# A change to a kernel

A Trainium2 kernel in raw Bass. Each change is traced through the code before it is run; then its result is given, and at the end why.

## The inputs

From the reference program:

~~~python
D_MODEL = 1024
BATCH = 1
SEQ = 256
DEPTH = 1
DEC_BATCH = 8
DEC_SEQ = 1
PAST_LEN = 2048
PAGE_SIZE = 128
N_META = 16
N_HEADS = 8
Q_RANK = 256
KV_RANK = 256
NOPE_DIM = 64
ROPE_DIM = 32
QK_DIM = NOPE_DIM + ROPE_DIM
V_DIM = D_MODEL // N_HEADS
ROPE_BASE = 10000.0
ATTN_SCALE = 1.0 / math.sqrt(QK_DIM)
POOL_WIDTH = D_MODEL // 2
POOL_WINDOWS = (2, 4, 8, 16)
N_POOL_GROUPS = len(POOL_WINDOWS)
POOL_GROUP = POOL_WIDTH // N_POOL_GROUPS
POOL_OUT_GROUP = D_MODEL // N_POOL_GROUPS
POOL_HIST = max(POOL_WINDOWS) - 1
N_EXPERTS = 32
TOP_K = 4
D_FF = D_MODEL
SWIGLU_LIMIT = 7.0
SWIGLU_ALPHA = 1.702
MOE_BLOCK = 128
Q_BLOCK = 128
EPS = 1e-6
IN_COLS = Q_RANK + KV_RANK + ROPE_DIM + POOL_WIDTH + 2 * D_MODEL
kernel_name = 'mla_pool_moe_hybrid_step'
~~~

The reference program's inputs, by name, type and shape:

~~~text
x_prompt: float32 [1, 256, 1024]
x_sample: float32 [8, 1, 1024]
cache_ckv: float32 [1, 160, 128, 256]
cache_krope: float32 [1, 160, 128, 32]
state_pool: float32 [1, 8, 15, 512]
page_table: int32 [8, 16]
meta_tokens: float32 [16, 1024]
norm1_g: float32 [1, 1024]
w_in: float32 [1, 1024, 3104]
q_norm_g: float32 [1, 256]
w_uq: float32 [1, 256, 768]
kv_norm_g: float32 [1, 256]
w_uk: float32 [1, 8, 64, 256]
w_uv: float32 [1, 8, 256, 128]
w_pool: float32 [1, 4, 128, 256]
pool_scale: float32 [1, 1024]
w_out: float32 [1, 1024, 1024]
norm2_g: float32 [1, 1024]
w_router: float32 [1, 1024, 32]
b_router: float32 [1, 32]
w_gate_up: float32 [1, 32, 1024, 2048]
b_gate_up: float32 [1, 32, 2048]
w_down: float32 [1, 32, 1024, 1024]
b_down: float32 [1, 32, 1024]
final_norm_g: float32 [1024]
~~~

## The kernel

This version passes the check below. Parts that the changes do not touch are left out, as marked.

~~~python
from contextlib import ExitStack
import concourse.bass as bass
from concourse import mybir
F32 = mybir.dt.float32
I32 = mybir.dt.int32
U32 = mybir.dt.uint32
ALU = mybir.AluOpType
ACT = mybir.ActivationFunctionType
AX = mybir.AxisListType
P = 128
D = 1024
KD = D // P
SEQ, META, NB = 256, 16, 8
LP = META + SEQ
T = LP + NB
ROWS = (P, P, T - 2 * P)
NT = len(ROWS)
LAST = LP - 2 * P
# ... lines 19 to 23 left out
QK = NO + R
PW = 512
G = 4
HIST = 15
# ... lines 28 to 33 stand in the diff
LIMIT, ALPHA = 7.0, 1.702
QKV = 2 * C + R
SLOT = 4096
NSLOT = 6
NEG = -1.0e30
CONST = {}
# ... lines 40 to 47 left out
def build(nc, a, o):
    with ExitStack() as ctx:
        def sem(name):
            return ctx.enter_context(nc.semaphore(name))
        arena = ctx.enter_context(nc.sbuf_tensor("arena", [P, 53200], F32))
        ps = ctx.enter_context(nc.psum_tensor("ps", [P, 8, 512], F32))
        top = [0]
        def at(start, n):
            return arena[:, start:start + n]
        def take(n):
            start = top[0]
            top[0] += n
            assert top[0] <= 53200, top[0]
            return start
        ring0 = take(NSLOT * SLOT)
        slot = [at(ring0 + SLOT * c, SLOT) for c in range(NSLOT)]
# ... lines 64 to 78 left out
        o_part = at(ring0 + 5 * SLOT, NB * C).rearrange("p (b c) -> p b c", b=NB)
        w_p = slot[5].rearrange("p (k n) -> p k n", k=KD)
        x = at(take(NT * D), NT * D).rearrange("p (t d) -> p t d", t=NT)
        start = take(NT * D)
# ... lines 83 to 89 stand in the diff
        zsq = at(zsq0, 4 * T).rearrange("p (k t) -> p k t", k=4)
        mT = at(start, KD * T).rearrange("p (k t) -> p k t", k=KD)
        start = take(CT * H * NO)
        norm2_g = at(start, D)
# ... lines 94 to 96 left out
        w_rt = at(start, KD * NE).rearrange("p (k e) -> p k e", k=KD)
        b_rt = at(start + KD * NE, NE)
# ... lines 99 to 105 left out
        const = {k: at(con0 + s, n) for k, (s, n) in CONST.items()}
# ... lines 107 to 109 left out
        small = at(take(64), 64)
# ... lines 111 to 132 left out
        probs0 = take(2 * 512)
        probs = at(probs0, 2 * 512).rearrange("p (u k) -> p u k", u=2)
        probsT0 = take(2 * 512)
        probsT = at(probsT0, 2 * 512).rearrange("p (u k) -> p u k", u=2)
        sig0 = take(2 * T + 16)
        sig = at(sig0, 2 * T).rearrange("p (k t) -> p k t", k=2)
        pool_a = at(probs0, LP)
        pool_b = at(probs0 + 512, LP)
        sp_rows = at(probsT0, PW)[0:NB * HIST, :]
        p_rows = at(zsq0, PW)[0:HIST, :]
# ... lines 143 to 170 stand in the diff
        in_x, in_const, in_vec, in_g2 = sem("in_x"), sem("in_const"), sem("in_vec"), sem("in_g2")
        in_qkv = [sem("in_qkv_a"), sem("in_qkv_b")]
        in_uq, in_uk, in_uv, in_pool, in_p, in_hist, in_pt = (
            sem(n) for n in ("in_uq", "in_uk", "in_uv", "in_pool", "in_p", "in_hist", "in_pt"))
        in_gab = [sem(f"in_gab{j}") for j in range(4)]
        in_wo = [sem("in_wo0"), sem("in_wo1")]
        in_router, in_final = sem("in_router"), sem("in_final")
        in_cache = [sem("in_cache0"), sem("in_cache1")]
        in_chunk = [sem(f"in_chunk{c}") for c in range(NSLOT)]
        in_bias = sem("in_bias")
        out_small, out_y = sem("out_small"), sem("out_y")
        ones_ready, kr_weights, uq_weights, zeros_ready, idx_ready = (
            sem(n) for n in ("ones_ready", "kr_weights", "uq_weights", "zeros_ready", "idx_ready"))
        idx_copied = sem("idx_copied")
        dve_step, act_step, pool_step = sem("dve_step"), sem("act_step"), sem("pool_step")
        sumsq, meansq, root, xn_ready = sem("sumsq"), sem("meansq"), sem("root"), sem("xn_ready")
        pe_vec, vec_ready, pe_hT, hT_act, hT_dve = (
            sem(n) for n in ("pe_vec", "vec_ready", "pe_hT", "hT_act", "hT_dve"))
        pe_z, zsq_ready, z_copied, kr_rot = (sem(n) for n in ("pe_z", "zsq_ready", "z_copied", "kr_rot"))
        pe_stat, r_ready, c_ready = sem("pe_stat"), sem("r_ready"), sem("c_ready")
# ... lines 191 to 195 left out
        pe_q, q_ready, pe_v, v_ready = sem("pe_q"), sem("q_ready"), sem("pe_v"), sem("v_ready")
        pe_cout, cout_ready, pe_prow, prow_ready = (
            sem(n) for n in ("pe_cout", "cout_ready", "pe_prow", "prow_ready"))
        pe_ql, ql_ready = sem("pe_ql"), sem("ql_ready")
        pe_kt, kt_act, kt_dve, q_batch, s_done, s_max, e_ready = (
            sem(n) for n in ("pe_kt", "kt_act", "kt_dve", "q_batch", "s_done", "s_max", "e_ready"))
        pe_pt, pt_ready, pv_done, o_ready = (sem(n) for n in ("pe_pt", "pt_ready", "pv_done", "o_ready"))
        merge_in, pe_merge, merge_act = sem("merge_in"), sem("pe_merge"), sem("merge_act")
        pe_k, k_ready, pe_s, s_masked, p_exp, p_norm = (
            sem(n) for n in ("pe_k", "k_ready", "pe_s", "s_masked", "p_exp", "p_norm"))
        pe_pT, pT_ready, pe_a, a_merged = (sem(n) for n in ("pe_pT", "pT_ready", "pe_a", "a_merged"))
        pe_gab, gab_exp, sig_ready, pe_y, y_merged = (
            sem(n) for n in ("pe_gab", "gab_exp", "sig_ready", "pe_y", "y_merged"))
        s2_masked, p2_exp, p2_norm, pe_p2T, p2T_ready, pe_a2, a2_merged = (
            sem(n) for n in ("s2_masked", "p2_exp", "p2_norm", "pe_p2T", "p2T_ready", "pe_a2", "a2_merged"))
        pe_wo, x_mid = sem("pe_wo"), sem("x_mid")
        h2_ready, pe_h2T, h2T_act, h2T_dve = (sem(n) for n in ("h2_ready", "pe_h2T", "h2T_act", "h2T_dve"))
        pe_logit, top_ready, e_top, sel_ready, pe_rank, rank_ready, most_ready = (
            sem(n) for n in ("pe_logit", "top_ready", "e_top", "sel_ready", "pe_rank", "rank_ready", "most_ready"))
        slot_free = [sem(f"slot_free{c}") for c in range(NSLOT)]
# ... lines 216 to 225 stand in the diff
        cache_c_rows = a["cache_ckv"].rearrange("l n (q i) c -> (l n q) (i c)", i=4)
# ... lines 227 to 234 stand in the diff
            sp.dma_start(x[META:P, 0, :], a["x_prompt"][0, 0:P - META, :]).then_inc(in_x, 16)
            sp.dma_start(x[:, 1, :], a["x_prompt"][0, P - META:2 * P - META, :]).then_inc(in_x, 16)
            sp.wait_ge(x_zero, 1)
# ... lines 238 to 248 left out
            sp.dma_start(o["pool_s"][0, :, 0:HIST - 1, :], a["state_pool"][0, :, 1:HIST, :]).then_inc(out_small, 16)
# ... lines 250 to 261 left out
            for n in range(2):
                if n == 1:
                    sp.wait_ge(pe_merge, 3)
                sp.dma_start(slot[4 + n].rearrange("p (k n) -> p k n", k=KD),
                             a["w_out"][0].rearrange("(k p) n -> p k n", p=P)[:, :, 512 * n:512 * n + 512]
                             ).then_inc(in_wo[n], 16)
            sp.wait_ge(pe_merge, 4)
            sp.dma_start(w_rt, a["w_router"][0].rearrange("(k p) e -> p k e", p=P)).then_inc(in_router, 16)
# ... lines 270 to 300 stand in the diff
            sp.dma_start(o["y_s"][:, 0, :], h2[LAST:LAST + NB, 2, :]).then_inc(out_y, 16)
            sp.wait_ge(out_y, 64)
        @block.gpsimd
        def _(pool):
            made = [0]
            def link(ins):
                made[0] += 1
                ins.then_inc(pool_step, 1)
                pool.wait_ge(pool_step, made[0])
# ... lines 310 to 372 left out
        def _(pe):
            mm = nc.tensor.matmul
# ... lines 375 to 400 left out
            for k in range(CT):
                bank = 3 if k == 0 else 4
# ... lines 403 to 426 left out
            for g in range(G):
                bank = (6, 7, 6, 7)[g]
# ... lines 429 to 438 left out
            for h in range(H):
                bank = 1 + h % 4
# ... lines 441 to 465 left out
            for t in range(NT):
                rows = ROWS[t] if t < 2 else LAST
# ... lines 468 to 478 left out
            for t in range(NT):
                bank = 5 + t
# ... lines 481 to 569 left out
            for h in range(H):
# ... lines 571 to 616 left out
                mm(ps[:, 3, 0:2 * P], vals[:, 0, P * h:P * h + P], ET[:, 0:2 * P], start=True, stop=False,
                   skip_group_check=True)
                mm(ps[:, 3, P:2 * P], vals[:, 1, P * h:P * h + P], ET[:, 2 * P:3 * P], start=False, stop=True,
                   skip_group_check=True).then_inc(pe_a, 1)
                if h % 4 == 3:
# ... lines 622 to 629 left out
                    for hh in range(4):
                        for kb in range(3):
                            n = P if kb < 2 else LAST
                            m = mm(ps[:, 7, LAST * hh:LAST * hh + LAST],
# ... lines 634 to 636 left out
                if h % 2:
                    pe.wait_ge(gab_exp, h + 1)
                    pe.sem_inc(slot_free[h // 2], 1)
# ... lines 640 to 671 stand in the diff
                    mm(ps[:, 5, NE * t:NE * t + NE], const["before"] if s == t else ones, sel[:, s, :],
                       start=(s == 0), stop=(s == t))
# ... lines 674 to 751 stand in the diff
        def _(act):
            def copy(out, in_):
                return act.activation(out, in_, ACT.Copy)
# ... lines 755 to 763 left out
            copy(vecT, ps[:, 7, 0:VECS]).then_inc(vec_ready, 1)
            act.wait_ge(vec_ready, 1)
            for k in range(0, KD, 2):
                act.wait_ge(pe_hT, k + 1)
                act.activation(hT[:, k, :], ps[:, k % 4, 0:T], ACT.Copy, scale=vecT[:, k:k + 1]).then_inc(hT_act, 1)
            for j in range(4):
                act.wait_ge(z_copied, j + 1)
                act.activation(zsq[:, j, :], zT[:, j, :], ACT.Square).then_inc(zsq_ready, 1)
# ... lines 772 to 788 left out
            for j in range(6):
                act.wait_ge(pe_v, j + 1)
                rows = P if j < 4 else LAST
# ... lines 792 to 810 left out
            def exponents(u, b):
                act.wait_ge(s_max, 2 * b + 2)
                act.activation(probs[:, u, :], ps[:, 6, :], ACT.Exp, bias=small[:, 12 + u:13 + u], scale=SCALE,
                               accum_out=small[:, 14 + u:15 + u]).then_inc(e_ready, 1)
# ... lines 815 to 831 left out
            act.activation(at(merge0 + 320, P)[0:NB, :], at(merge0 + 192, P)[0:NB, :], ACT.Exp,
                           scale=SCALE).then_inc(merge_act, 1)
            act.activation(at(merge0 + 904, 32)[0:NB, 0:H], at(merge0 + 896, 8)[0:NB, :], ACT.Exp,
                           scale=SCALE).then_inc(merge_act, 1)
            for h in range(H):
# ... lines 837 to 840 left out
                for j, (lo, hi) in enumerate(((0, P), (P, 3 * P))):
                    e = probs[:, h % 2, lo:hi]
                    act.activation(e, e, ACT.Exp, bias=small[:, 20 + j:21 + j], scale=SCALE,
                                   accum_out=small[:, 24 + j:25 + j]).then_inc(p_exp, 1)
                if h % 4 == 3:
                    act.wait_ge(s2_masked, h // 4 + 1)
                    act.activation(probs_last, probs_last, ACT.Exp, bias=small[:, 28:29], scale=SCALE,
                                   accum_out=small[:, 30:31]).then_inc(p2_exp, 1)
# ... lines 849 to 851 left out
                act.activation(sig[:, :, :], ps[:, 4:6, 0:T], ACT.Exp, scale=-1.0).then_inc(gab_exp, 1)
                if h + 1 < H:
                    act.wait_ge(pe_k, h + 2)
                    copy(kT[0:NO, (h + 1) % 2, :], ps[0:NO, 0, 0:LP]).then_inc(k_ready, 1)
                act.wait_ge(pe_pT, h + 1)
                copy(probsT[:, h % 2, 0:3 * P], ps[:, 2, 0:3 * P]).then_inc(pT_ready, 1)
                if h % 4 == 3:
                    g = h // 4
                    act.wait_ge(pe_p2T, g + 1)
                    copy(probs2T[:, g, 0:2, :], ps[:, 2, 0:2 * P].rearrange("p (k q) -> p k q", k=2)
                         ).then_inc(p2T_ready, 1)
# ... lines 863 to 902 stand in the diff
            steps = [0]
            def link(ins):
                steps[0] += 1
                ins.then_inc(dve_step, 1)
                dve.wait_ge(dve_step, steps[0])
            def row_scale(n0):
# ... lines 909 to 915 stand in the diff
            dve.wait_ge(in_pt, 16)
            dve.wait_ge(in_const, 16)
            for g in range(4):
                q = slice(32 * g, 32 * g + 32)
                dve.tensor_scalar(idx[q, :], pt[q, g::4], 32.0, const["mod32"][q, :], ALU.mult, ALU.add
# ... lines 921 to 927 left out
            for k in range(1, KD, 2):
                dve.wait_ge(pe_hT, k + 1)
                dve.tensor_scalar(hT[:, k, :], ps[:, k % 4, 0:T], vecT[:, k:k + 1], None, ALU.mult).then_inc(hT_dve, 1)
# ... lines 931 to 1067 left out
            for h in range(H):
# ... lines 1069 to 1084 left out
                if h % 4 == 3:
# ... lines 1086 to 1092 left out
                    dve.tensor_scalar(probs_last, probs_last, small[:, 31:32], None, ALU.mult).then_inc(p2_norm, 1)
# ... lines 1094 to 1107 left out
                if h % 4 == 3:
                    g = h // 4
                    last = small2.rearrange("p (h t) -> p h t", h=4)
                    dve.wait_ge(pe_a2, g + 1)
                    link(dve.tensor_tensor(last, ps[:, 7, 0:4 * LAST].rearrange("p (h t) -> p h t", h=4),
# ... lines 1113 to 1142 stand in the diff
            fourth = top8[:, :, 3:4].to_broadcast([P, NT, NE])
            dve.tensor_tensor(rt[:, 0, :, :], lg, best, ALU.subtract).then_inc(top_ready, 1)
            link(dve.tensor_tensor(rt[:, 2, :, :], lg, fourth, ALU.is_gt))
            link(dve.tensor_tensor(rt[:, 3, :, :], lg, fourth, ALU.is_equal))
            left = small[:, 36:36 + NT]
            link(dve.tensor_reduce(left, rt[:, 2, :, :], AX.X, ALU.add))
# ... lines 1149 to 1167 left out
            pr = ps[:, 5, 0:NT * NE].rearrange("p (t e) -> p t e", t=NT)
            link(dve.scalar_tensor_tensor(out=rank[:, :, 0:NE], in0=pr, scalar=1.0, in1=sel, op0=ALU.add,
                                          op1=ALU.mult))
            dve.tensor_scalar(rank[:, :, 0:NE], rank[:, :, 0:NE], -1.0, None, ALU.add).then_inc(rank_ready, 1)
# ... lines 1172 to 1219 stand in the diff
            for t in range(NT):
                n = ROWS[t]
                dve.scalar_tensor_tensor(out=h2[0:n, t, :], in0=x[0:n, t, :], scalar=small[0:n, 16 + t:17 + t],
                                         in1=final_g[0:n, :], op0=ALU.mult, op1=ALU.mult).then_inc(y_final, 1)
INS = ("x_prompt", "x_sample", "cache_ckv", "cache_krope", "state_pool", "page_table", "meta_tokens", "norm1_g",
       "w_in", "q_norm_g", "w_uq", "kv_norm_g", "w_uk", "w_uv", "w_pool", "pool_scale", "w_out", "norm2_g",
       "w_router", "b_router", "w_gate_up", "b_gate_up", "w_down", "b_down", "final_norm_g")
# ... lines 1227 to 1272 left out
~~~

## The check

Each version is built for the chip and then run in the instruction-level simulator with its race detector on. The run must end, and the outputs must be finite and agree with the reference within bounds. A version can fail by a data race, a semaphore race, a deadlock, NaN or inf, wrong values, a read of memory that it has not written, or a refusal by the build. The simulator fills memory that was never written with NaN and refuses most reads of bytes that still belong to an earlier tile.

## Change 1, to the kernel above

~~~diff
--- before.py
+++ after.py
@@ -28,6 +28,7 @@
 PAGES, PAGE, PAST = 16, 128, 2048
 NE = 32
 SL = 64
+NP = NE // 2
 PASSES = -(-T // SL)
 SCALE = (NO + R) ** -0.5
 EPS = 1e-6
@@ -83,7 +84,8 @@
         xn = at(start, NT * D).rearrange("p (t d) -> p t d", t=NT)
         vals = xn
         h2 = xn
-        hT = at(take(KD * T), KD * T).rearrange("p (k t) -> p k t", k=KD)
+        hT0 = take(KD * T)
+        hT = at(hT0, KD * T).rearrange("p (k t) -> p k t", k=KD)
         start = take(KD * T)
         zT = at(start, 4 * T).rearrange("p (k t) -> p k t", k=4)
         zsq0 = start + 4 * T
@@ -143,28 +145,28 @@
         s_rows = at(zsq0 + PW, PW)[0:NB, :]
         probs_last = kr_cs[:, 0:LP]
         merge0 = probs0
+        y_short = at(probs0, 512)
+        sq_mid = at(probsT0, D)
         top_front = top[0]
         top[0] = overlay
         lg = at(take(NT * NE), NT * NE).rearrange("p (t e) -> p t e", t=NT)
         top8 = at(take(NT * 8), NT * 8).rearrange("p (t e) -> p t e", t=NT)
         rt = at(take(4 * NT * NE), 4 * NT * NE).rearrange("p (n t e) -> p n t e", n=4, t=NT)
         sel = at(take(NT * NE), NT * NE).rearrange("p (t e) -> p t e", t=NT)
-        rank = at(take(NT * (NE + 1)), NT * (NE + 1)).rearrange("p (t e) -> p t e", t=NT)
-        gates = at(take(NT * (NE + 1)), NT * (NE + 1)).rearrange("p (t e) -> p t e", t=NT)
+        rank = at(take(NT * (NE + 2)), NT * (NE + 2)).rearrange("p (t e) -> p t e", t=NT)
+        gates = at(take(NT * (NE + 2)), NT * (NE + 2)).rearrange("p (t e) -> p t e", t=NT)
         most = at(take(2), 2)
         most_i = at(take(2), 2).bitcast(I32)
-        pick = at(take(NT * SL), NT * SL).rearrange("p (t s) -> p t s", t=NT)
-        pickg = at(take(NT * 2 * SL), NT * 2 * SL).rearrange("p (t u s) -> p t u s", t=NT, u=2)
+        pick = at(take(NT * P), NT * P).rearrange("p (t u s) -> p t u s", t=NT, u=2)
+        pickg = at(take(NT * P), NT * P).rearrange("p (t u s) -> p t u s", t=NT, u=2)
         pickT = at(take(NT * P), NT * P).rearrange("p (t n) -> p t n", t=NT)
-        xg = at(take(KD * SL), KD * SL).rearrange("p (k s) -> p k s", k=KD)
-        gate = at(take(512), 512)
-        sgm = at(take(512), 512)
-        up = at(take(512), 512)
-        upg = at(take(512), 512)
-        hid = at(take(512), 512)
-        hidT = at(take(512), 512).rearrange("p (j n) -> p j n", j=4)
-        ye = at(take(512), 512)
-        bias = at(take(3 * 512), 3 * 512)[0:2, :].rearrange("p (g n) -> p g n", g=3)
+        xg = at(take(KD * P), KD * P).rearrange("p (k s) -> p k s", k=KD)
+        y_last = at(take(512), 512)[0:64, :]
+        bias = at(take(3 * D), 3 * D)[0:2, :]
+        assert 4 * D <= 2 * KD * T
+        gate, sgm, up = (at(hT0 + D * j, D) for j in range(3))
+        hidT = at(hT0 + 3 * D, D).rearrange("p (j n) -> p j n", j=KD)
+        hid, ye = up, gate
         top[0] = max(top[0], top_front)
         ident = const["ident"]
         half = const["half"][0:2, :]
@@ -216,10 +218,11 @@
         x_zero, out_pool, sum_kept = sem("x_zero"), sem("out_pool"), sem("sum_kept")
         pick_ready, pickg_ready, pe_gather, xg_ready = (
             sem(n) for n in ("pick_ready", "pickg_ready", "pe_gather", "xg_ready"))
-        pe_gu, gate_ready, up_ready, upg_ready, sgm_ready, hid_ready = (
-            sem(n) for n in ("pe_gu", "gate_ready", "up_ready", "upg_ready", "sgm_ready", "hid_ready"))
-        pe_pick, pickT_ready, pe_hidT, hidT_ready, pe_down, ye_ready = (
-            sem(n) for n in ("pe_pick", "pickT_ready", "pe_hidT", "hidT_ready", "pe_down", "ye_ready"))
+        pe_gu, gate_ready, up_ready, sgm_ready, hid_ready = (
+            sem(n) for n in ("pe_gu", "gate_ready", "up_ready", "sgm_ready", "hid_ready"))
+        pe_pick, pickT_ready, pe_hidT, hidT_act, hidT_dve, pe_down, ye_ready = (
+            sem(n) for n in ("pe_pick", "pickT_ready", "pe_hidT", "hidT_act", "hidT_dve", "pe_down", "ye_ready"))
+        short_out = sem("short_out")
         pe_comb, y_added, y_final = sem("pe_comb"), sem("y_added"), sem("y_final")
         block = ctx.enter_context(nc.Block())
         win = a["w_in"].rearrange("l (k p) n -> p (l k) n", p=P)
@@ -227,8 +230,6 @@
         cache_r_rows = a["cache_krope"].rearrange("l n (q i) c -> (l n q) (i c)", i=4)
         gu_rows = a["w_gate_up"].rearrange("l e (k p) n -> p (l e k) n", p=P)
         dn_rows = a["w_down"].rearrange("l e (k p) n -> p (l e k) n", p=P)
-        bgu_rows = a["b_gate_up"].rearrange("l e (g u n) -> u (l e) g n", g=2, u=2)
-        bdn_rows = a["b_down"].rearrange("l e (u n) -> u (l e) n", u=2)
         @block.sync
         def _(sp):
             sp.dma_start(x[0:META, 0, :], a["meta_tokens"]).then_inc(in_x, 16)
@@ -270,31 +271,27 @@
             sp.dma_start(b_rt, a["b_router"].to_broadcast([P, NE])).then_inc(in_router, 16)
             sp.dma_start(final_g, a["final_norm_g"].rearrange("(a n) -> a n", a=1).to_broadcast([P, D])
                          ).then_inc(in_final, 16)
-            def expert_weights(e, n):
-                for c in range(4):
-                    sp.wait_ge(slot_free[c], n + 1)
-                    sp.dma_start(slot[c].rearrange("p (k n) -> p k n", k=2),
-                                 gu_rows[:, bass.ds(e * KD + 2 * c, 2), :]).then_inc(in_chunk[c], 16)
-                sp.wait_ge(h2_ready, 1)
-                sp.wait_ge(out_small, 144)
-                sp.wait_ge(pe_down, n)
-                sp.dma_start(bias[:, 0:2, :], bgu_rows[:, bass.ds(e, 1), :, :].rearrange("u e g n -> u (e g) n")
-                             ).then_inc(in_bias, 16)
-                sp.dma_start(bias[:, 2, :], bdn_rows[:, bass.ds(e, 1), :].rearrange("u e n -> u (e n)")
-                             ).then_inc(in_bias, 16)
+            def pair_weights(p, n):
+                def load(c, second, rows, k, count):
+                    sp.wait_ge(slot_free[c], 2 * n + 1 + second)
+                    e = 2 * p + c % 2
+                    sp.dma_start(slot[c].rearrange("p (k n) -> p k n", k=count),
+                                 rows[:, bass.ds(e * KD + k, count), :]).then_inc(in_chunk[c], 16)
+                for c in range(NSLOT):
+                    load(c, 0, gu_rows, 2 * (c // 2), 2)
                 for c in range(2):
-                    sp.wait_ge(slot_free[4 + c], n + 1)
-                    sp.dma_start(slot[4 + c].rearrange("p (k n) -> p k n", k=4),
-                                 dn_rows[:, bass.ds(e * KD + 4 * c, 4), :]).then_inc(in_chunk[4 + c], 16)
-            with sp.Fori(0, NE) as e:
-                expert_weights(e, e)
+                    load(c, 1, gu_rows, 6, 2)
+                for c in range(2, NSLOT):
+                    load(c, 1, dn_rows, 4 * (c // 2 - 1), 4)
+            with sp.Fori(0, NP) as p:
+                pair_weights(p, p)
             sp.wait_ge(most_ready, 1)
             count = sp.value_load(most_i[0:1, 0:1], min_val=0, max_val=T)
             with sp.If(count > SL):
                 with sp.Fori(0, PASSES - 1) as j:
-                    with sp.Fori(0, NE) as e:
-                        expert_weights(e, j * NE + e + NE)
-            sp.wait_ge(y_final, 1 + NT)
+                    with sp.Fori(0, NP) as p:
+                        pair_weights(p, j * NP + p + NP)
+            sp.wait_ge(y_final, 2 + NT)
             sp.dma_start(o["y_p"][0, 0:P - META, :], h2[META:P, 0, :]).then_inc(out_y, 16)
             sp.dma_start(o["y_p"][0, P - META:2 * P - META, :], h2[:, 1, :]).then_inc(out_y, 16)
             sp.dma_start(o["y_p"][0, 2 * P - META:SEQ, :], h2[0:LAST, 2, :]).then_inc(out_y, 16)
@@ -640,32 +637,52 @@
             pe.wait_ge(a2_merged, 2)
             pe.wait_ge(y_merged, H)
             pe.wait_ge(a_merged, H)
+            pe.wait_ge(in_wo[0], 16)
+            pe.wait_ge(in_wo[1], 16)
+            w_out = [slot[4 + n].rearrange("p (k n) -> p k n", k=KD) for n in range(2)]
+            rows = ROWS[2]
+            for k in range(KD):
+                for n in range(2):
+                    m = mm(ps[32 * n:32 * n + rows, 0, :], mT[:, k, 2 * P:T], w_out[n][:, k, :],
+                           start=(k == 0), stop=(k == KD - 1))
+            m.then_inc(pe_wo, 1)
+            def project(t, bank):
+                for n in range(2):
+                    for k in range(KD):
+                        m = mm(ps[:, bank + n, :], mT[:, k, P * t:P * t + P], w_out[n][:, k, :],
+                               start=(k == 0), stop=(k == KD - 1))
+                    m.then_inc(pe_wo, 1)
+            def turn_h2(t, j, banks):
+                n = ROWS[t]
+                pe.wait_ge(h2_ready, 2 + j)
+                for k in range(KD):
+                    m = nc.tensor.transpose(ps[:, banks[k // 4], P * (k % 4):P * (k % 4) + n],
+                                            h2[0:n, t, P * k:P * k + P], ident[0:n, 0:n])
+                    if k % 4 == 3:
+                        m.then_inc(pe_h2T, 1)
+            def logits(t, j):
+                pe.wait_ge(h2T_act, j + 1)
+                pe.wait_ge(h2T_dve, j + 1)
+                for k in range(KD):
+                    m = mm(ps[0:ROWS[t], 7, NE * t:NE * t + NE], hT[:, k, P * t:P * t + ROWS[t]], w_rt[:, k, :],
+                           start=(k == 0), stop=(k == KD - 1))
+                m.then_inc(pe_logit, 1)
+            project(0, 2)
+            pe.wait_ge(short_out, 1)
+            mm(ps[0:rows, 1, :], ident[32:32 + rows, 32:32 + rows], y_short[32:32 + rows, :], start=True, stop=True
+               ).then_inc(pe_wo, 1)
+            project(1, 4)
+            pe.wait_ge(x_mid, 6)
             for n in range(2):
-                pe.wait_ge(in_wo[n], 16)
-                w = slot[4 + n].rearrange("p (k n) -> p k n", k=KD)
-                for t in range(NT):
-                    out = ps[:, 3 * n + t, :] if t < 2 else ps[0:ROWS[2], 3 * n + 2, :]
-                    for k in range(KD):
-                        m = mm(out, mT[:, k, P * t:P * t + ROWS[t]], w[:, k, :], start=(k == 0), stop=(k == KD - 1))
-                    m.then_inc(pe_wo, 1)
-                pe.wait_ge(x_mid, 3 * n + 3)
                 pe.sem_inc(slot_free[4 + n], 1)
-            pe.wait_ge(h2_ready, 1 + NT)
-            for k in range(KD):
-                if k >= 4:
-                    pe.wait_ge(h2T_act if k % 2 == 0 else h2T_dve, (k - 4) // 2 + 1)
-                for t in range(NT):
-                    m = nc.tensor.transpose(ps[:, k % 4, P * t:P * t + ROWS[t]], h2[0:ROWS[t], t, P * k:P * k + P],
-                                            ident[0:ROWS[t], 0:ROWS[t]])
-                m.then_inc(pe_h2T, 1)
+            turn_h2(2, 0, (0, 1))
+            turn_h2(0, 1, (2, 3))
             pe.wait_ge(in_router, 32)
-            pe.wait_ge(h2T_act, 4)
-            pe.wait_ge(h2T_dve, 4)
-            for t in range(NT):
-                for k in range(KD):
-                    m = mm(ps[0:ROWS[t], 4, NE * t:NE * t + NE], hT[:, k, P * t:P * t + ROWS[t]], w_rt[:, k, :],
-                           start=(k == 0), stop=(k == KD - 1))
-            m.then_inc(pe_logit, 1)
+            logits(2, 0)
+            logits(0, 1)
+            turn_h2(1, 2, (4, 5))
+            logits(1, 2)
+            pe.wait_ge(h2T_dve, 3)
             pe.wait_ge(sel_ready, 1)
             for t in range(NT):
                 for s in range(t + 1):
@@ -674,78 +691,116 @@
             for s in range(NT):
                 m = mm(ps[0:1, 5, NE * NT:NE * NT + NE], ones[:, 0:1], sel[:, s, :], start=(s == 0), stop=(s == NT - 1))
             m.then_inc(pe_rank, 1)
+            pe.sem_inc(pe_comb, 1)
             def gather(count):
                 pe.wait_ge(pick_ready, count)
                 for k in range(KD):
                     for t in range(NT):
-                        m = mm(ps[:, 5, SL * k:SL * k + SL], h2[:, t, P * k:P * k + P], pick[:, t, :],
-                               start=(t == 0), stop=(t == NT - 1))
+                        m = mm(ps[:, 6 + k // 4, P * (k % 4):P * (k % 4) + P], h2[:, t, P * k:P * k + P],
+                               pick[:, t, :, :].rearrange("p u s -> p (u s)"), start=(t == 0), stop=(t == NT - 1))
                 m.then_inc(pe_gather, 1)
-            def expert(n, extra, ahead):
+            def pair(n, extra, ahead):
                 if not ahead:
+                    pe.wait_ge(y_added, 3 * n + 3)
                     gather(n + extra + 1)
                 pe.wait_ge(xg_ready, n + extra + 1)
-                for c in range(4):
-                    pe.wait_ge(in_chunk[c], 16 * n + 16)
-                    w = slot[c].rearrange("p (k g u n) -> p k g u n", k=2, g=2, u=2)
-                    for kk in range(2):
-                        k = 2 * c + kk
-                        for g in range(2):
-                            for u in range(2):
-                                m = mm(ps[SL * u:SL * u + SL, g, :], xg[:, k, :], w[:, kk, g, u, :],
-                                       start=(k == 0), stop=False, skip_group_check=True)
-                    m.then_inc(slot_free[c], 1)
-                pe.wait_ge(in_bias, 32 * n + 32)
-                for g in range(2):
-                    m = mm(ps[:, g, :], half, bias[:, g, :], start=False, stop=True, skip_group_check=True)
-                m.then_inc(pe_gu, 1)
                 pe.wait_ge(pickg_ready, n + extra + 1)
                 for t in range(NT):
-                    m = nc.tensor.transpose(ps[:, 2, P * t:P * t + P], pickg[:, t, :, :].rearrange("p u s -> p (u s)"),
+                    m = nc.tensor.transpose(ps[:, 7, P * t:P * t + P], pickg[:, t, :, :].rearrange("p u s -> p (u s)"),
                                             ident)
                 m.then_inc(pe_pick, 1)
-                pe.wait_ge(hid_ready, n + 1)
-                for j in range(4):
-                    m = nc.tensor.transpose(ps[:, 3, P * j:P * j + P], hid[:, P * j:P * j + P], ident)
-                m.then_inc(pe_hidT, 1)
-                pe.wait_ge(hidT_ready, n + 1)
+                pe.wait_ge(in_bias, 32 * n + 32)
+                pe.wait_ge(y_added, 3 * n + 1)
+                for b in range(3):
+                    mm(ps[:, b, :], half, bias[:, 512 * b:512 * b + 512], start=True, stop=False,
+                       skip_group_check=True)
+                for c in range(4):
+                    s0 = 2 * (c % 3)
+                    w = []
+                    for e in range(2):
+                        pe.wait_ge(in_chunk[s0 + e], 32 * n + 16 + 16 * (c // 3))
+                        w.append(slot[s0 + e].rearrange("p (k b n) -> p k b n", k=2, b=4))
+                    order = ([(kk, b) for b in (0, 2, 1, 3) for kk in range(2)] if c == 3 else
+                             [(kk, b) for kk in range(2) for b in range(4)])
+                    for j, (kk, b) in enumerate(order):
+                        for e in range(2):
+                            m = mm(ps[SL * e:SL * e + SL, b, :], xg[:, 2 * c + kk, SL * e:SL * e + SL],
+                                   w[e][:, kk, b, :], start=(b == 3 and c == 0 and kk == 0),
+                                   stop=(b < 3 and c == 3 and kk == 1), skip_group_check=True)
+                            if j == 7:
+                                m.then_inc(slot_free[s0 + e], 1)
+                        if c == 3 and j == 3:
+                            m.then_inc(pe_gu, 1)
+                mm(ps[:, 3, :], half, bias[:, 512 * 3:512 * 4], start=False, stop=True, skip_group_check=True
+                   ).then_inc(pe_gu, 1)
+                if ahead:
+                    pe.wait_ge(pickT_ready, n + 1)
+                    pe.wait_ge(y_added, 3 * n + 3)
+                    gather(n + 2)
+                pe.wait_ge(gate_ready, 2 * n + 2)
+                mm(ps[:, 0, :], half, bias[:, 2 * D:2 * D + 512], start=True, stop=False, skip_group_check=True)
+                pe.wait_ge(y_added, 3 * n + 2)
+                for u in range(2):
+                    pe.wait_ge(hid_ready, 2 * n + u + 1)
+                    for j in range(4):
+                        m = nc.tensor.transpose(ps[:, 4 + u, P * j:P * j + P],
+                                                hid[:, 512 * u + P * j:512 * u + P * j + P], ident)
+                    m.then_inc(pe_hidT, 1)
                 for c in range(2):
-                    pe.wait_ge(in_chunk[4 + c], 16 * n + 16)
-                    w = slot[4 + c].rearrange("p (k u n) -> p k u n", k=4, u=2)
-                    for kk in range(4):
-                        for u in range(2):
-                            m = mm(ps[SL * u:SL * u + SL, 4, :], hidT[:, kk, SL * c:SL * c + SL], w[:, kk, u, :],
-                                   start=(c == 0 and kk == 0), stop=False, skip_group_check=True)
-                    m.then_inc(slot_free[4 + c], 1)
-                mm(ps[:, 4, :], half, bias[:, 2, :], start=False, stop=True, skip_group_check=True).then_inc(pe_down, 1)
-                if ahead:
-                    gather(n + 2)
-                pe.wait_ge(ye_ready, n + 1)
+                    s0 = 2 + 2 * c
+                    pe.wait_ge(hidT_act if c == 0 else hidT_dve, n + 1)
+                    w = []
+                    for e in range(2):
+                        pe.wait_ge(in_chunk[s0 + e], 32 * n + 32)
+                        w.append(slot[s0 + e].rearrange("p (k u n) -> p k u n", k=4, u=2))
+                    order = ([(kk, u) for u in range(2) for kk in range(4)] if c == 1 else
+                             [(kk, u) for kk in range(4) for u in range(2)])
+                    for j, (kk, u) in enumerate(order):
+                        for e in range(2):
+                            m = mm(ps[SL * e:SL * e + SL, u, :], hidT[:, 4 * c + kk, SL * e:SL * e + SL],
+                                   w[e][:, kk, u, :], start=(u == 1 and c == 0 and kk == 0),
+                                   stop=(u == 0 and c == 1 and kk == 3), skip_group_check=True)
+                            if j == 7:
+                                m.then_inc(slot_free[s0 + e], 1)
+                        if c == 1 and j == 3:
+                            m.then_inc(pe_down, 1)
+                mm(ps[:, 1, :], half, bias[:, 2 * D + 512:3 * D], start=False, stop=True, skip_group_check=True
+                   ).then_inc(pe_down, 1)
                 pe.wait_ge(pickT_ready, n + 1)
-                for t in range(NT):
-                    if t != 1:
-                        pe.wait_ge(y_added, 3 * n + t // 2)
-                    first = 6 if t != 1 else 0
-                    for u in range(2):
-                        m = mm(ps[:, first + u, :], pickT[SL * u:SL * u + SL, t, :], ye[SL * u:SL * u + SL, :],
+                pe.wait_ge(ye_ready, 2 * n + 1)
+                pe.wait_ge(hid_ready, 2 * n + 2)
+                for u in range(2):
+                    if u == 1:
+                        pe.wait_ge(ye_ready, 2 * n + 2)
+                    for t in range(2):
+                        m = mm(ps[:, 2 + 2 * t + u, :], pickT[:, t, :], ye[:, 512 * u:512 * u + 512],
                                start=True, stop=True)
-                    m.then_inc(pe_comb, 1)
-                pe.wait_ge(y_added, 3 * n + 2)
+                        if u == 1:
+                            m.then_inc(pe_comb, 1)
+                pe.wait_ge(xg_ready, n + extra + (2 if ahead else 1))
+                for u in range(2):
+                    m = mm(ps[32 * u:32 * u + 32, 6, :], pickT[:, 2, 0:32], ye[:, 512 * u:512 * u + 512],
+                           start=True, stop=True)
+                m.then_inc(pe_comb, 1)
             gather(1)
-            with pe.Fori(0, NE) as e:
-                expert(e, 0, True)
+            with pe.Fori(0, NP) as p:
+                pair(p, 0, True)
             pe.wait_ge(most_ready, 1)
             count = pe.value_load(most_i[0:1, 0:1], min_val=0, max_val=T)
             with pe.If(count > SL):
                 with pe.Fori(0, PASSES - 1) as j:
-                    with pe.Fori(0, NE) as e:
-                        expert(j * NE + e + NE, 1, False)
+                    with pe.Fori(0, NP) as p:
+                        pair(j * NP + p + NP, 1, False)
+            pe.wait_ge(y_final, 1)
+            for u in range(2):
+                m = mm(ps[0:32, u, :], ident[0:64, 32 * u:32 * u + 32], y_last, start=True, stop=True)
+            m.then_inc(pe_wo, 1)
         def row_norm(act, n0):
             for t in range(NT):
                 act.activation(sq_junk2[0:ROWS[t], :], x[0:ROWS[t], t, :], ACT.Square,
                                accum_out=small[0:ROWS[t], t:t + 1]).then_inc(sumsq, 1)
                 act.wait_ge(sumsq, 3 * n0 + t + 1)
-            act.wait_ge(meansq, n0 + 1 if n0 == 0 else n0 + 3)
+            act.wait_ge(meansq, 1 if n0 == 0 else 7)
             act.activation(small[:, 8:8 + NT], small[:, 4:4 + NT], ACT.Sqrt).then_inc(root, 1)
         sq_junk2 = xn[:, 0, :]
         @block.scalar
@@ -863,40 +918,56 @@
                     copy(probs2T[0:LAST, g, 2, :], ps[0:LAST, 2, 2 * P:3 * P]).then_inc(p2T_ready, 1)
             act.wait_ge(pe_k, H)
             act.dma_start(norm2_g, a["norm2_g"].to_broadcast([P, D])).then_inc(in_g2, 16)
-            act.wait_ge(x_mid, 6)
-            row_norm(act, 1)
-            for k in range(0, KD, 2):
-                act.wait_ge(pe_h2T, k + 1)
-                copy(hT[:, k, :], ps[:, k % 4, 0:T]).then_inc(h2T_act, 1)
+            act.wait_ge(pe_wo, 1)
+            copy(y_short[32:64, :], ps[32:64, 0, :]).then_inc(short_out, 1)
+            for j, t in enumerate((2, 0, 1)):
+                n = ROWS[t]
+                act.wait_ge(x_mid, (4, 4, 6)[j])
+                act.activation(sq_mid[0:n, :], x[0:n, t, :], ACT.Square, accum_out=small[0:n, t:t + 1]
+                               ).then_inc(sumsq, 1)
+                act.wait_ge(meansq, 4 + j)
+                act.activation(small[0:n, 8 + t:9 + t], small[0:n, 4 + t:5 + t], ACT.Sqrt).then_inc(root, 1)
+            for j, (t, bank) in enumerate(((2, 0), (0, 2), (1, 4))):
+                act.wait_ge(pe_h2T, 2 * j + 1)
+                copy(hT[:, 0:4, P * t:P * t + ROWS[t]],
+                     ps[:, bank, :].rearrange("p (k n) -> p k n", k=4)[:, :, 0:ROWS[t]]).then_inc(h2T_act, 1)
             act.wait_ge(top_ready, 1)
             act.activation(rt[:, 1, :, :], rt[:, 0, :, :], ACT.Exp).then_inc(e_top, 1)
             def take_gathered(count):
                 act.wait_ge(pe_gather, count)
-                copy(xg, ps[:, 5, :].rearrange("p (k s) -> p k s", k=KD)).then_inc(xg_ready, 1)
-            def expert(n, extra, ahead):
+                copy(xg, ps[:, 6:8, :].rearrange("p b (k s) -> p (b k) s", k=4)).then_inc(xg_ready, 1)
+            def pair(p, n, extra, ahead):
+                act.dma_start(bias[:, 0:2 * D], a["b_gate_up"][0, bass.ds(2 * p, 2), :]).then_inc(in_bias, 16)
+                act.dma_start(bias[:, 2 * D:3 * D], a["b_down"][0, bass.ds(2 * p, 2), :]).then_inc(in_bias, 16)
                 if not ahead:
                     take_gathered(n + extra + 1)
-                act.wait_ge(gate_ready, n + 1)
-                act.activation(sgm, gate, ACT.Sigmoid, scale=ALPHA).then_inc(sgm_ready, 1)
                 act.wait_ge(pe_pick, n + 1)
-                act.wait_ge(pe_comb, 3 * n)
-                copy(pickT, ps[:, 2, 0:NT * P].rearrange("p (t n) -> p t n", t=NT)).then_inc(pickT_ready, 1)
-                act.wait_ge(pe_hidT, n + 1)
-                copy(hidT, ps[:, 3, :].rearrange("p (j n) -> p j n", j=4)).then_inc(hidT_ready, 1)
-                act.wait_ge(pe_down, n + 1)
-                copy(ye, ps[:, 4, :]).then_inc(ye_ready, 1)
+                act.wait_ge(pe_comb, 3 * n + 1)
+                copy(pickT, ps[:, 7, 0:NT * P].rearrange("p (t n) -> p t n", t=NT)).then_inc(pickT_ready, 1)
+                for u in range(2):
+                    half_row = slice(512 * u, 512 * u + 512)
+                    act.wait_ge(gate_ready, 2 * n + u + 1)
+                    act.activation(sgm[:, half_row], gate[:, half_row], ACT.Sigmoid, scale=ALPHA
+                                   ).then_inc(sgm_ready, 1)
+                act.wait_ge(pe_hidT, 2 * n + 1)
+                copy(hidT[:, 0:4, :], ps[:, 4, :].rearrange("p (j n) -> p j n", j=4)).then_inc(hidT_act, 1)
                 if ahead:
                     take_gathered(n + 2)
+                for u in range(2):
+                    act.wait_ge(pe_down, 2 * n + u + 1)
+                    copy(ye[:, 512 * u:512 * u + 512], ps[:, u, :]).then_inc(ye_ready, 1)
+            act.wait_ge(rank_ready, 1)
+            act.wait_ge(out_small, 144)
             take_gathered(1)
-            with act.Fori(0, NE) as e:
-                expert(e, 0, True)
+            with act.Fori(0, NP) as p:
+                pair(p, p, 0, True)
             act.wait_ge(most_ready, 1)
             count = act.value_load(most_i[0:1, 0:1], min_val=0, max_val=T)
             with act.If(count > SL):
                 with act.Fori(0, PASSES - 1) as j:
-                    with act.Fori(0, NE) as e:
-                        expert(j * NE + e + NE, 1, False)
-            act.wait_ge(y_final, 1)
+                    with act.Fori(0, NP) as p:
+                        pair(p, j * NP + p + NP, 1, False)
+            act.wait_ge(y_final, 2)
             row_norm(act, 2)
         @block.vector
         def _(dve):
@@ -909,7 +980,7 @@
                 dve.wait_ge(sumsq, 3 * n0 + 3)
                 dve.tensor_scalar(small[:, 4:4 + NT], small[:, 0:NT], 1.0 / D, EPS, ALU.mult, ALU.add
                                   ).then_inc(meansq, 1)
-                dve.wait_ge(root, n0 + 1 if n0 == 0 else n0 + 3)
+                dve.wait_ge(root, 1 if n0 == 0 else 7)
                 link(dve.reciprocal(small[:, 16:16 + NT], small[:, 8:8 + NT]))
             link(dve.memset(small, 1.0))
             dve.memset(x[:, 2, :], 0.0).then_inc(x_zero, 1)
@@ -1113,30 +1184,48 @@
                                            sga_last[:, 4 * g:4 * g + 4, :], ALU.mult))
                     dve.tensor_tensor(mT[:, 4 * g:4 * g + 4, 2 * P:LP], mT[:, 4 * g:4 * g + 4, 2 * P:LP], last,
                                       ALU.add).then_inc(a2_merged, 1)
-            for j in range(6):
-                n, t = j // 3, j % 3
-                dve.wait_ge(pe_wo, j + 1)
+            dve.memset(h2[:, 2, :], 0.0).then_inc(h2_ready, 1)
+            dve.wait_ge(out_small, 144)
+            link(dve.memset(lg, 0.0))
+            def add_half(t, n, bank, count):
+                dve.wait_ge(pe_wo, count)
                 xr = x[0:ROWS[t], t, 512 * n:512 * n + 512]
-                dve.tensor_tensor(xr, xr, ps[0:ROWS[t], j, :], ALU.add).then_inc(x_mid, 1)
-            dve.wait_ge(x_mid, 6)
-            row_scale(1)
-            dve.wait_ge(in_g2, 16)
-            dve.memset(h2[:, 2, :], 0.0).then_inc(h2_ready, 1)
-            dve.wait_ge(h2_ready, 1)
-            for t in range(NT):
+                dve.tensor_tensor(xr, xr, ps[0:ROWS[t], bank, :], ALU.add).then_inc(x_mid, 1)
+            def scale_rows(t, j):
                 n = ROWS[t]
+                dve.wait_ge(sumsq, 4 + j)
+                dve.tensor_scalar(small[0:n, 4 + t:5 + t], small[0:n, t:t + 1], 1.0 / D, EPS, ALU.mult, ALU.add
+                                  ).then_inc(meansq, 1)
+                dve.wait_ge(root, 4 + j)
+                link(dve.reciprocal(small[0:n, 16 + t:17 + t], small[0:n, 8 + t:9 + t]))
                 dve.scalar_tensor_tensor(out=h2[0:n, t, :], in0=x[0:n, t, :], scalar=small[0:n, 16 + t:17 + t],
                                          in1=norm2_g[0:n, :], op0=ALU.mult, op1=ALU.mult).then_inc(h2_ready, 1)
-            for k in range(1, KD, 2):
-                dve.wait_ge(pe_h2T, k + 1)
-                dve.tensor_copy(hT[:, k, :], ps[:, k % 4, 0:T]).then_inc(h2T_dve, 1)
-            dve.wait_ge(out_small, 144)
-            link(dve.memset(lg, 0.0))
-            dve.wait_ge(pe_logit, 1)
+            def take_h2T(t, j, bank):
+                dve.wait_ge(pe_h2T, 2 * j + 2)
+                dve.tensor_copy(hT[:, 4:8, P * t:P * t + ROWS[t]],
+                                ps[:, bank, :].rearrange("p (k n) -> p k n", k=4)[:, :, 0:ROWS[t]]
+                                ).then_inc(h2T_dve, 1)
+            dve.wait_ge(short_out, 1)
+            add_half(2, 0, 0, 1)
+            add_half(0, 0, 2, 2)
+            add_half(0, 1, 3, 3)
+            add_half(2, 1, 1, 4)
+            dve.wait_ge(in_g2, 16)
+            dve.wait_ge(x_mid, 4)
+            scale_rows(2, 0)
+            scale_rows(0, 1)
+            add_half(1, 0, 4, 5)
+            add_half(1, 1, 5, 6)
+            take_h2T(2, 0, 1)
+            take_h2T(0, 1, 3)
+            dve.wait_ge(x_mid, 6)
+            scale_rows(1, 2)
+            take_h2T(1, 2, 5)
+            dve.wait_ge(pe_logit, NT)
             dve.wait_ge(in_router, 32)
             for t in range(NT):
                 n = ROWS[t]
-                link(dve.tensor_tensor(lg[0:n, t, :], ps[0:n, 4, NE * t:NE * t + NE], b_rt[0:n, :], ALU.add))
+                link(dve.tensor_tensor(lg[0:n, t, :], ps[0:n, 7, NE * t:NE * t + NE], b_rt[0:n, :], ALU.add))
             for t in range(NT):
                 link(dve.max(top8[:, t, :], lg[:, t, :]))
             best = top8[:, :, 0:1].to_broadcast([P, NT, NE])
@@ -1172,48 +1261,63 @@
             link(dve.tensor_reduce(most[0:1, 0:1], ps[0:1, 5, NT * NE:NT * NE + NE], AX.X, ALU.max))
             dve.tensor_copy(most_i[0:1, 0:1], most[0:1, 0:1]).then_inc(most_ready, 1)
             dve.wait_ge(rank_ready, 1)
-            def choose(e, count, first):
-                iota = const["iota"][:, first].unsqueeze(1).to_broadcast([P, NT, SL])
-                dve.tensor_tensor(pick, iota, rank[:, :, e].to_broadcast([P, NT, SL]), ALU.is_equal
-                                  ).then_inc(pick_ready, 1)
+            def choose(experts, count, first):
+                iota = const["iota"][:, first].unsqueeze(1).unsqueeze(1).to_broadcast([P, NT, 2, SL])
+                dve.tensor_tensor(pick, iota, rank[:, :, experts].unsqueeze(3).to_broadcast([P, NT, 2, SL]),
+                                  ALU.is_equal).then_inc(pick_ready, 1)
                 dve.wait_ge(pick_ready, count)
-                dve.tensor_tensor(pickg, pick.unsqueeze(2).to_broadcast([P, NT, 2, SL]),
-                                  gates[:, :, e].unsqueeze(2).to_broadcast([P, NT, 2, SL]), ALU.mult
-                                  ).then_inc(pickg_ready, 1)
-            def expert(e, n, extra, first, ahead):
-                if not ahead:
-                    choose(bass.ds(e, 1), n + extra + 1, first)
-                dve.wait_ge(pe_gu, n + 1)
-                dve.tensor_scalar(gate, ps[:, 0, :], LIMIT, None, ALU.min).then_inc(gate_ready, 1)
-                dve.tensor_scalar(up, ps[:, 1, :], LIMIT, -LIMIT, ALU.min, ALU.max).then_inc(up_ready, 1)
-                dve.wait_ge(gate_ready, n + 1)
-                dve.wait_ge(up_ready, n + 1)
-                dve.scalar_tensor_tensor(out=upg, in0=up, scalar=1.0, in1=gate, op0=ALU.add, op1=ALU.mult
-                                         ).then_inc(upg_ready, 1)
-                dve.wait_ge(upg_ready, n + 1)
-                dve.wait_ge(sgm_ready, n + 1)
-                dve.tensor_tensor(hid, upg, sgm, ALU.mult).then_inc(hid_ready, 1)
+                dve.tensor_tensor(pickg, pick, gates[:, :, experts].unsqueeze(3).to_broadcast([P, NT, 2, SL]),
+                                  ALU.mult).then_inc(pickg_ready, 1)
+            def pair(p, n, extra, first, ahead):
                 if ahead:
                     dve.wait_ge(pe_gather, n + 1)
                     dve.wait_ge(pe_pick, n + 1)
-                    choose(bass.ds(e + 1, 1), n + 2, first)
-                dve.wait_ge(y_added, 3 * n)
-                for t in range(NT):
-                    dve.wait_ge(pe_comb, 3 * n + t + 1)
-                    b0 = 6 if t != 1 else 0
-                    dve.tensor_tensor(x[:, t, :], x[:, t, :], ps[:, b0:b0 + 2, :].rearrange("p b n -> p (b n)"),
+                    choose(bass.ds(2 * p + 2, 2), n + 2, first)
+                else:
+                    choose(bass.ds(2 * p, 2), n + extra + 1, first)
+                for u in range(2):
+                    at_u = slice(512 * u, 512 * u + 512)
+                    dve.wait_ge(pe_gu, 2 * n + u + 1)
+                    dve.tensor_scalar(gate[:, at_u], ps[:, u, :], LIMIT, None, ALU.min).then_inc(gate_ready, 1)
+                    dve.tensor_scalar(up[:, at_u], ps[:, 2 + u, :], LIMIT, -LIMIT, ALU.min, ALU.max
+                                      ).then_inc(up_ready, 1)
+                    dve.wait_ge(gate_ready, 2 * n + u + 1)
+                    dve.wait_ge(up_ready, 4 * n + 2 * u + 1)
+                    dve.scalar_tensor_tensor(out=up[:, at_u], in0=up[:, at_u], scalar=1.0, in1=gate[:, at_u],
+                                             op0=ALU.add, op1=ALU.mult).then_inc(up_ready, 1)
+                    dve.wait_ge(up_ready, 4 * n + 2 * u + 2)
+                    dve.wait_ge(sgm_ready, 2 * n + u + 1)
+                    dve.tensor_tensor(hid[:, at_u], up[:, at_u], sgm[:, at_u], ALU.mult).then_inc(hid_ready, 1)
+                dve.wait_ge(pe_hidT, 2 * n + 2)
+                dve.tensor_copy(hidT[:, 4:8, :], ps[:, 5, :].rearrange("p (j n) -> p j n", j=4)
+                                ).then_inc(hidT_dve, 1)
+                dve.wait_ge(y_added, 3 * n + 3)
+                for t in range(2):
+                    dve.wait_ge(pe_comb, 3 * n + t + 2)
+                    dve.tensor_tensor(x[:, t, :], x[:, t, :],
+                                      ps[:, 2 + 2 * t:4 + 2 * t, :].rearrange("p b n -> p (b n)"),
                                       ALU.add).then_inc(y_added, 1)
-            choose(slice(0, 1), 1, slice(0, SL))
-            with dve.Fori(0, NE) as e:
-                expert(e, e, 0, slice(0, SL), True)
-            dve.wait_ge(y_added, 3 * NE)
+                dve.wait_ge(pe_comb, 3 * n + 4)
+                dve.tensor_tensor(y_last, y_last, ps[0:64, 6, :], ALU.add).then_inc(y_added, 1)
+            link(dve.memset(y_last, 0.0))
+            dve.sem_inc(y_added, 3)
+            choose(slice(0, 2), 1, slice(0, SL))
+            with dve.Fori(0, NP) as p:
+                pair(p, p, 0, slice(0, SL), True)
+            dve.wait_ge(y_added, 3 * NP + 3)
             dve.wait_ge(most_ready, 1)
             count = dve.value_load(most_i[0:1, 0:1], min_val=0, max_val=T)
             with dve.If(count > SL):
                 with dve.Fori(0, PASSES - 1) as j:
-                    with dve.Fori(0, NE) as e:
-                        expert(e, j * NE + e + NE, 1, bass.ds((j + 1) * SL, SL), False)
-                dve.wait_ge(y_added, 3 * NE * PASSES)
+                    with dve.Fori(0, NP) as p:
+                        pair(p, j * NP + p + NP, 1, bass.ds((j + 1) * SL, SL), False)
+                dve.wait_ge(y_added, 3 * NP * PASSES + 3)
+            dve.memset(small[:, 40:41], 0.0).then_inc(y_final, 1)
+            dve.wait_ge(pe_wo, 7)
+            last = x[0:ROWS[2], 2, :]
+            dve.tensor_tensor(last, last, ps[0:ROWS[2], 0:2, :].rearrange("p b n -> p (b n)"), ALU.add
+                              ).then_inc(y_final, 1)
+            dve.wait_ge(y_final, 2)
             dve.memset(small[:, 40:41], 0.0).then_inc(y_final, 1)
             row_scale(2)
             dve.wait_ge(in_final, 16)
~~~

### Trace

1. The diff, in order:
 - New `NP = 16`; `hT0` named.
 - New `y_short`, `sq_mid`; `rank`/`gates` widen to NE+2; `pick`, `pickg`, `xg` widen to 128 slots; `y_last`; `bias` is 3*D wide; `gate`, `sgm`, `up`, `hidT` move onto `hT0`; `hid = up`, `ye = gate`.
 - Semaphores: `upg_ready` gone; `hidT_act`, `hidT_dve`, `short_out` new.
 - SP: `pair_weights`, the bias loads removed, last wait `y_final, 2 + NT`.
 - PE: projection in banks 0-5, per-row-tile transposes, logits in bank 7, `pair`, a final copy of `y_last`.
 - ACT: `y_short`, per-tile norm, `pair` with bias DMAs.
 - DVE: `add_half`, `scale_rows`, `take_h2T`, `choose` for two experts, `pair`, the tail adding `y_last`.

2. Space in the moved buffers. T = 280, so two takes of KD*T give 4480 elements; `4 * D` = 4096 fits. hT is last read by `logits`, mT by `project`; `gate` is first written after `pe_gu` 1, later in PE order. The Trainium skill's TensorE page says matmuls complete in program order, so both reads are over.

3. Projection. `pe_wo` counts: short tile 1, `project(0, 2)` 2 and 3, identity matmul 4, `project(1, 4)` 5 and 6. `add_half` waits 1, 2, 3, 4, 5, 6 with banks 0, 2, 3, 1, 4, 5. The two halves of the short tile start at partitions 0 and 32 of bank 0, separate quadrants, so interleaved `start` flags do not clear each other. ACT reads `ps[32:64, 0, :]`, of which 56-63 are outside this matmul's 24 rows; the identity matmul takes only 32:56 of `y_short`. Earlier writes of bank 0 are partly left out.

4. Norm counts. Do `meansq` waits 4, 5, 6 match? The old wait for n0 = 1 was 4, so the value stood at 3 before it; `scale_rows` adds 4, 5, 6 and `row_norm` 2 waits 7. `root` agrees. `sumsq` goes 3, 4, 5, 6, then 7-9. ACT reaches its third square at `x_mid` 6, while DVE before `scale_rows(1, 2)` needs only `pe_h2T` 4, for which PE needs `x_mid` 6 and `h2_ready` 3. No cycle.

5. Transposes and logits. PE waits `x_mid` 6 before reusing banks 0-3, and 4-5 later. `pe_h2T` is 2j+1, 2j+2 for ACT and DVE. `pe_logit` reaches 3 = NT. Logits in bank 7 follow `a2_merged` 2.

6. Weight slots, n = 0, 7, 15. Each slot is loaded twice per pair, waiting `slot_free` 2n+1 and 2n+2; PE waits `in_chunk` 32n+16 and 32n+32. For n = 7: frees 15 and 16, chunks 240 and 256; for n = 15: 31, 32, 496, 512. Slots 0 and 1 take k 6-7 second, slots 2-5 the down weights. Each slot has one increment per use at `j == 7`. Closed.

7. Pair banks. Does the next pair's bias matmul hit unread sums? `y_added` is seeded with 3; pair n-1 leaves 3n+1 after banks 2-3 are read, 3n+2 after 4-5, 3n+3 after 6. PE waits exactly these before banks 2-3, 4-5 and `gather(n + 2)`. Bank 7 waits `pickT_ready` n+1; bank 6's combine waits `xg_ready` n+2. Banks 0-1 are reused after `gate_ready` 2n+2. Each sum in banks 0-3 has its `start` once per quadrant set.

8. Aliases. `ye` half u is written after `pe_down` 2n+u+1, which follows both `hid_ready` waits on PE, so DVE has finished with `gate`. The next `gate` follows `pe_gu` of pair n+1, after the combines in PE order. The next bias DMAs follow `pe_down` 2n+2 on ACT. Closed.

9. Last ahead trip, p = 15: `choose(bass.ds(32, 2))` reads columns 32 and 33 of `rank` and `gates`. Their fill lies in lines left out. The gathered pair is never combined, since the extra passes choose again with count n+2.

10. The conditional passes. n = 16 gives choose, gather and xg counts of 18, one above the 17 of step 9. `y_added` ends at 51 after the first pass. Consistent.

11. The tail. PE waits `y_final` 1 and makes `pe_wo` 7; DVE adds into x and ACT waits `y_final` 2. Increments of `y_final` on DVE, in order: new `memset(small[:, 40:41])` 1, `tensor_tensor(last, ...)` 2, then the retained context line `dve.memset(small[:, 40:41], 0.0).then_inc(y_final, 1)` 3, then the loop `for t in range(NT)` 4, 5, 6. Does SP wait for 6? It has `sp.wait_ge(y_final, 2 + NT)` = 5. Before the change there was one memset and three rows, total 4, and the wait was `1 + NT` = 4, an exact match.

12. What 5 covers: h2 tiles 0 and 1. The third output DMA reads `h2[0:LAST, 2, :]` and the fourth `h2[LAST:LAST + NB, 2, :]`, while the t = 2 `scalar_tensor_tensor` writes `h2[0:24, 2, :]` with increment 6. No other SP wait stands between 5 and those DMAs; `out_y` is waited only at the end. The two preceding DMAs on the queue provide no order against DVE. Write and read are unordered on every schedule.

13. Weighing. Counts elsewhere close; the unseen fills of steps 3 and 9 do not touch used results. The `y_final` total of 6 against a wait of 5 is certain. The forecast is that the race detector reports the final DVE write of h2 tile 2 against the output DMA; stale values could follow, but the race would be the report.

Verdict before the run: it fails with a data race (chance of passing: 4 in 100).

### Result

The version failed with a data race.

~~~text
RaceCondition: Single-core race (core 0)
READ(arena) without proper synchronization with prior op WRITE(arena) which is DVE instruction #592, but this READ is only synchronized with DVE instructions through #591. The current op is SDMA packets on HWDGE queue of SP (qSPDynamicHW) engines 0,1,2,3,4,5,6,7,8,9,10,11,12,13,14,15 (#221 on engine 0).
Prior Instruction I-3306 : DVE TensorScalarPtr out=[dt.float32@arena_set+29696:[[53200, 24], [1, 1024]]] in=[dt.float32@arena_set+26624:[[53200, 24], [1, 1024]], dt.float32@arena_set+42522:[[53200, 24], [1, 1]], dt.float32@arena_set+36736:[[53200, 24], [1, 1024]]] op0=AluOpType.mult reverse0=False op1=AluOpType.mult reverse1=False apply_transpose=False is_tensor_scalar_addr=False is_scalar_tensor_tensor=True is_tensor_tensor_scan=False negate_second_output=False  update:S[y_final]++1
Current Instruction I-326 :  SP DMACopy out=[dt.float32@out_y_p_set+245760:[[1024, 16], [1, 1024]]] in=[dt.float32@arena_set+29696:[[53200, 16], [1, 1024]]] queue=qSPDynamicHW mode=Copy oob_is_err=True cce_op=AluOpType.bypass single_packet=False ant_dge_precooked=True  update:S[out_y]+=16
~~~

## Trying a fix

Step 11 found this fault. DVE #592, I-3306, is its t = 2 row write of h2, the sixth `y_final` increment; I-326 is SP's third `y_p` DMA, released by `sp.wait_ge(y_final, 2 + NT)` at 5, hence "only through #591". The wait has to count two steps before the rows plus NT.

~~~diff
--- before.py
+++ after.py
@@ -292,5 +292,5 @@
                     with sp.Fori(0, NP) as p:
                         pair_weights(p, j * NP + p + NP)
-            sp.wait_ge(y_final, 2 + NT)
+            sp.wait_ge(y_final, 3 + NT)
             sp.dma_start(o["y_p"][0, 0:P - META, :], h2[META:P, 0, :]).then_inc(out_y, 16)
             sp.dma_start(o["y_p"][0, P - META:2 * P - META, :], h2[:, 1, :]).then_inc(out_y, 16)
~~~

DVE makes three increments of `y_final` before the row loop, so `3 + NT` = 6 is reached exactly when the last row write is done, and all four output DMAs follow it. The count is reachable, so no deadlock comes from it. The race stood at the end of the program, so earlier parts ran; what remains is likely a value error. Chance of passing: 88 in 100.

The patched version passed the check.

The run confirms that the race is gone and the count of 6 reachable; the patched version was not run on a chip. "The wait has to count two steps before the rows plus NT" is wrong: three increments precede the rows, as the forecast has it. The patch cures the fault and, as the wait did before the change, holds all four stores until the last row write. The first two stores read only tiles 0 and 1 and would be covered by a count of 5. Dropping the retained `memset` before `row_scale(2)` with its increment is another place to mend.

## Why change 1 failed

The rule, from the code and the message, is that, with no drain, barrier or later compute instruction of that engine behind it, an engine's last write is covered by a count only if that count cannot be reached without that write's increment. Before the change, one memset and three rows made exactly the 4 of `1 + NT`. A chip would be exposed as well: the Trainium skill's architecture page calls unsynchronised concurrent access to the same memory a real hazard, and the store could send stale rows of y (not run).

The trace in hindsight. The forecast of the trace was right, and steps 11 and 12 decided it. One detail of step 1 is false: `pickg` did not widen, since it already held `NT * 2 * SL` elements, 2 x 64 = 128 per row tile; only `pick` and `xg` grew to that. The forecast does not rest on it. The patched version differs from the failing one by one line only, so its pass settles, for the simulator, the doubts left in step 3 (rows 56-63 of bank 0) and step 9 (columns 32 and 33 of `rank` and `gates`). Both of those steps rested on left-out lines. Whether that run entered the conditional passes of step 10 is not shown.

To carry over. When a change adds increments to a semaphore that an output store waits on, list every increment in order, the kept ones in context lines included, and check that the awaited count cannot be reached before the increment of the last write that the store reads.
